# A change to a kernel

A Trainium2 kernel in raw Bass. Each change is traced through the code before it is run; then its result is given, and at the end why.

## The inputs

From the reference program:

~~~python
D_MODEL = 1024
BATCH = 1
SEQ = 512
DEPTH = 1
MIX_W = 1024
CONV_K = 3
CONV_GROUPS = 8
N_HEADS = 16
HEAD_DIM = 64
N_KV = 4
HPG = N_HEADS // N_KV
KV_W = N_KV * HEAD_DIM
L_CMP = 32
STRIDE_CMP = 16
CMP_HIDDEN = 128
L_SEL = 64
N_SEL_BLOCKS = 16
WINDOW = 512
Q_BLOCK = 16
CHUNK = 128
GM_GROUPS = 8
GM_GW = MIX_W // GM_GROUPS
N_BRANCH = 3
EPS = 1e-6
NEG = -1e30
A_OFF = 0
A_COLS = 4 * MIX_W
B_OFF = A_OFF + A_COLS
B_COLS = 2 * MIX_W + 6 * KV_W + 3 * N_HEADS
C_OFF = B_OFF + B_COLS
C_COLS = 3 * MIX_W
G_OFF = C_OFF + C_COLS
G_COLS = N_BRANCH * D_MODEL
IN_COLS = G_OFF + G_COLS
_first_inputs = first_inputs
_narrow_inputs = first_inputs
N_META = 16
BLOCK_Q = 128
SB_HEADS = 4
SP_HEADS = 4
IDX_HEADS = 8
IDX_DIM = 32
TOPK_MAX = 256
DF_HEADS = 4
N_BUCKETS = 32
MAX_DISTANCE = 128
N_BIAS_HEADS = SP_HEADS + DF_HEADS
D_FF = 2816
CONV_WIDTH = 3
NEG_INF = -1e30
SB_W = SB_HEADS * HEAD_DIM
SP_W = SP_HEADS * HEAD_DIM
DF_W = DF_HEADS * 2 * HEAD_DIM
D_IN = sum(SPLITS)
def setup_inputs(seed=0):
    out = dict(first_inputs(seed))
    for name, value in second_inputs(seed + 1).items():
        if name != "x":
            out[name + "_2"] = value
    for name, value in third_inputs(seed + 2).items():
        if name != "x":
            out[name + "_3"] = value
    return out
def setup_inputs(seed=0):
    import zlib
    import numpy as np
    out = dict(_drawn_inputs(seed))
    spreads = {}
    factors = {'lam_k1_2': 4.607,
     'norm_mix_g_3': 2.684,
     'fox_q_norm_g_3': 2.842,
     'fox_k_norm_g_3': 10.315,
     'conv_norm_g_3': 4.849,
     'conv_norm_b_3': 12.338,
     'norm_ffn_g_3': 3.605,
     'ffn_dw_b_3': 2.993}
    for name, (base, spread) in spreads.items():
        noise = np.random.default_rng([zlib.crc32(name.encode()), seed]).standard_normal(out[name].shape)
        drawn = base * np.exp(spread * noise) if base else spread * noise
        out[name] = __import__('jax').numpy.asarray(drawn.astype(out[name].dtype))
    for name, factor in factors.items():
        out[name] = (out[name] * factor).astype(out[name].dtype)
    return out
~~~

## The kernel

This version passes the check below. Parts that the changes do not touch are left out, as marked.

~~~python
# ... lines 1 to 3 stand in the diff
import concourse.bass as bass
from concourse import mybir
F32 = mybir.dt.float32
F32R = mybir.dt.float32r
ALU = mybir.AluOpType
ACT = mybir.ActivationFunctionType
AX_X = mybir.AxisListType.X
P = 128
D = 1024
KT = D // P
S = 512
META = 16
T2 = META + S
HD = 64
# ... lines 18 to 21 left out
MIX = 1024
NH, NKV = 16, 4
N_CMP = (S - 32) // 16 + 1
# ... lines 25 to 29 left out
HG = 4
HG_V = 96
CH = 64
CONV_W = 31
OFF = 512
TAB = OFF + P
LINE = 64
class Chain:
    def __init__(self, eng, done, base=0):
        self.eng, self.done, self.base, self.n = eng, done, base, 0
# ... lines 40 to 51 left out
class Halves:
    def __init__(self, hi, lo):
        self.hi, self.lo = hi, lo
    def tile(self, t, T, rows=P):
        return self.hi[0:rows, t, 0:T], self.lo[0:rows, t, 0:T]
class WeightStream:
    def __init__(self, nc, ctx, stream):
# ... lines 59 to 98 left out
        cols = slice(half * w, (half + 1) * w)
# ... lines 100 to 105 left out
def home(nc, name, shape, dtype=F32, tight=False):
    size = 4 * math.prod(shape[1:])
    with ExitStack() as ctx:
        tensor = ctx.enter_context(nc.sbuf_tensor(f"{name}_{nc.next_id()}", shape, dtype))
        if 0 < size % LINE <= LINE // 2 and not tight:
            ctx.enter_context(nc.sbuf_tensor(f"gap_{nc.next_id()}", [P, LINE // 8], F32))
        yield tensor
@contextmanager
def phase(nc, run=None):
    sems = [] if run is None else run.sems
    with ExitStack() as ctx:
        def sem(name):
            sems.append(nc.alloc_semaphore(f"{name}_{nc.next_id()}"))
            return sems[-1]
        def sbuf(name, shape, dtype=F32, tight=False):
            return ctx.enter_context(home(nc, name, shape, dtype, tight))
        def psum(name, shape):
            return ctx.enter_context(nc.psum_tensor(f"{name}_{nc.next_id()}", shape, F32))
# ... lines 124 to 129 left out
    def __init__(self, nc, block, sems):
        self.block, self.sems = block, sems
        self.arrived = nc.alloc_semaphore(f"arrived_{nc.next_id()}")
        self.sems.append(self.arrived)
        self.edges, self.dense = 0, None
# ... lines 135 to 139 left out
    def lanes(self, order, lanes, lead=0):
        dense = lanes[0] if isinstance(lanes[0], Dense) else None
        assert not lead or (dense is not None and self.dense is not None and lead <= 2 * KT)
        for _ in range(lead):
# ... lines 144 to 175 left out
        self.dense = dense
# ... lines 177 to 184 left out
    slots, fetches = 0, False
    def sp(self, sp):
        return iter(())
    def pe(self, pe):
        return iter(())
    def act(self, act):
        return iter(())
    def dve(self, dve):
        return iter(())
    def pool(self, pool):
        return iter(())
def paced(*spans):
    marks = []
    for lane, (weights, begin, end) in enumerate(spans):
# ... lines 199 to 203 left out
def ahead(dense, lead):
    first = sum(dense.weights[:lead])
    return -first / (sum(dense.weights) - first)
# ... lines 207 to 210 left out
        for _ in program:
# ... lines 212 to 236 left out
    def __init__(self, at, opens, closes, ks, products, act=None, dve=None, store=None, act_after=0, dve_after=0):
        self.at, self.opens, self.closes, self.ks, self.products = at, opens, closes, ks, products
        self.act, self.dve, self.store, self.act_after, self.dve_after = act, dve, store, act_after, dve_after
class Dense(Lane):
    def __init__(self, sem, psum, ws, units, chunks, banks=2, abreast=1, acc=None):
        self.ws, self.units, self.banks, self.abreast = ws, units, banks, abreast
# ... lines 243 to 246 left out
        self.slots = sum(unit.ks for unit in units) + 1
        self.weights = [1] * self.slots
        assert sum(len(unit.opens) for unit in units) == chunks == sum(unit.closes for unit in units)
        late, self.cuts, self.open_units = [], [], 0
        for unit in units:
# ... lines 252 to 255 left out
        for u, unit in enumerate(units):
# ... lines 257 to 259 left out
        for unit in units:
            self.open_units += not unit.closes
            self.done.append(self.open_units)
    def turn(self, k, unit):
        return k == min(1, unit.ks - 1)
    def wait_products(self, eng, u):
        unit = self.units[u]
# ... lines 267 to 278 left out
    def sp(self, sp):
        def finish(u):
            if self.units[u].store is not None:
                for v in range(max(0, u - 1), u + 1):
                    self.wait_unit(sp, v)
                self.units[u].store(sp)
        for u, unit in enumerate(self.units):
# ... lines 286 to 297 left out
        for u, unit in enumerate(self.units):
# ... lines 299 to 311 left out
    def pe(self, pe):
        for u, k in self.places():
            unit = self.units[u]
            if k == 0:
                for c in unit.opens:
                    self.ws.ready(pe, self.first, c)
                if u >= self.banks:
                    self.wait_unit(pe, u - self.banks)
# ... lines 320 to 327 left out
    def act(self, act):
        def finish(u):
            if self.units[u].act is not None:
                self.wait_products(act, u)
                self.wait_taken(act, u, self.units[u].act_after)
                self.units[u].act(act, self.acc[:, u % self.banks]).then_inc(self.taken[u % self.banks], 1)
        for u, unit in enumerate(self.units):
            for k in range(unit.ks):
                if self.turn(k, unit):
                    for c in self.cuts[u]:
                        self.ws.round(act, self.first, c + AHEAD)
                if k == min(3, unit.ks - 1) and u >= 1:
                    finish(u - 1)
                yield
        finish(len(self.units) - 1)
        for c in self.late:
            self.ws.round(act, self.first, c + AHEAD)
        yield
    def dve(self, dve):
        def finish(u):
            if self.units[u].dve is not None:
                self.wait_products(dve, u)
                self.wait_taken(dve, u, self.units[u].dve_after)
                self.units[u].dve(dve, self.acc[:, u % self.banks]).then_inc(self.taken[u % self.banks], 1)
        for u, unit in enumerate(self.units):
            for k in range(unit.ks):
                if k == min(3, unit.ks - 1) and u >= 1:
                    finish(u - 1)
                yield
        finish(len(self.units) - 1)
        yield
def three_products(pe, out, left, right, start, stop):
    pe.matmul(out, left[0], right[0], start=start, stop=False)
    pe.matmul(out, left[0], right[1], start=False, stop=False)
    return pe.matmul(out, left[1], right[0], start=False, stop=stop)
def feature_units(ws, at, source, n, w, act=None, dve=None, store=None, ready=None, act_after=0, dve_after=0):
    def unit(half):
        cols = slice(half * w, (half + 1) * w)
# ... lines 366 to 377 left out
def token_units(ws, at, source, tok, act, ready=None):
    nt = (tok + P - 1) // P
    def unit(t):
        rows = min(P, tok - t * P)
        cols = slice(t * P, t * P + rows)
# ... lines 383 to 395 left out
class HeadNorm(Lane):
    def __init__(self, sem, sbuf, psum, k, A, heads, dim, n, w, rows=P, gains=None):
        self.k, self.A, self.heads, self.dim, self.n, self.w, self.rows, self.gains = k, A, heads, dim, n, w, rows, gains
        self.per = max(1, P // dim)
        self.select = k.half_select if self.per == 2 else k.select
        self.groups = self.per * len(heads)
# ... lines 402 to 407 left out
        self.scale = sbuf("scale", [self.groups, n * w])
        self.sums = psum("sums", [P, n, 512])
        self.wide = psum("wide", [P, n, 512])
        self.slots = 2 * len(heads) + 4
        self.weights = [1] * self.slots
# ... lines 413 to 417 left out
        for i, (tile, _) in enumerate(self.heads):
# ... lines 419 to 428 left out
    def pe(self, pe):
# ... lines 430 to 438 left out
        for _ in range(4):
            yield
        rows_of = self.to_rows.rearrange("g a b -> g (a b)")
# ... lines 442 to 454 left out
        for _ in self.heads:
# ... lines 456 to 474 left out
class Part:
    def __init__(self, q, keys, table, values, gate=None, extra=None, penalty=None):
        self.q, self.keys, self.table, self.values = q, keys, table, values
        self.gate, self.extra, self.penalty = gate, extra, penalty
        self.nq, self.nk = q.shape[1], keys.shape[1]
        self.blocks = [(c, min(P, self.nk - c)) for c in range(0, self.nk, P)]
class PairAttend(Lane):
    ITEMS, TURN, WEIGH = 4, 3, 4
    def __init__(self, sem, sbuf, psum, k, groups, wide, longest, tables=None, score_sets=1):
        self.k, self.groups, self.tables, self.sets, self.longest = k, groups, tables, score_sets, longest
        self.items, self.of = [], []
# ... lines 486 to 489 left out
        N = len(self.items)
        self.last_of = [max(i for i in range(N) if self.of[i][0] == g) for g in range(len(groups))]
        self.at_once = [not joined and 2 * len(a.blocks) * a.nq <= 512 and len(set(kb for _, kb in a.blocks)) == 1 for a, _, joined in self.items]
        turns = [1 if joined or once else 2 for (_, _, joined), once in zip(self.items, self.at_once)]
        weights = [1 if joined else 2 for _, _, joined in self.items]
        self.weights_to = [sum(weights[:i]) for i in range(N + 1)]
        self.turns_to = [sum(turns[:i]) for i in range(N + 1)]
        self.penalties_to = [sum(part.penalty is not None for a, b, _ in self.items[:i] for part in (a, b)) for i in range(N + 1)]
        self.joined_to = [sum(joined for _, _, joined in self.items[:i]) for i in range(N + 1)]
        self.scores_ready, self.max_ready, self.exp_done = sem("scores_ready"), sem("max_ready"), sem("exp_done")
        self.row_inverted, self.weights_ready, self.turned = sem("row_inverted"), sem("weights_ready"), sem("turned")
        self.turned_read, self.weighted, self.out_read = sem("turned_read"), sem("weighted"), sem("out_read")
        self.biased, self.first_weighed, self.built = sem("biased"), sem("first_weighed"), sem("built")
        self.probs = sbuf("probs", [P, 2 * self.ITEMS, longest])
        self.bias_sum = sbuf("bias_sum", [P, longest]) if self.penalties_to[N] else None
        self.probs_t = sbuf("probs_t", [P, 4, 512])
        self.low = sbuf("low", [P, 2 * self.ITEMS, 1])
        self.row_sum = sbuf("row_sum", [P, 2 * self.ITEMS, 1])
        self.row_inv = sbuf("row_inv", [P, 2 * self.ITEMS, 1])
        self.scores = psum("scores", [P, 2 * score_sets, 1024 if wide else 512])
        self.turn = psum("turn", [P, 512])
        self.out_acc = psum("out_acc", [P, 512])
        self.slots = N + self.WEIGH + 1
        self.weights = [item[0].nk for item in self.items] + [P] * (self.WEIGH + 1)
# ... lines 514 to 529 left out
    def pe(self, pe):
        N = len(self.items)
# ... lines 532 to 570 left out
        for s in range(self.slots):
            turns = s - self.TURN if 0 <= s - self.TURN < N else None
# ... lines 573 to 581 left out
    def dve(self, dve):
        N = len(self.items)
        def invert(i):
            nq, at = self.items[i][0].nq, self.place(i, 0)
            dve.wait_ge(self.exp_done, 2 * i + 2)
            dve.reciprocal(self.row_inv[0:nq, at:at + 2, 0], self.row_sum[0:nq, at:at + 2, 0]).then_inc(self.row_inverted, 1)
        def lowest(i):
            n_biased = self.penalties_to[i]
            for m, part in ((0, self.items[i][0]), (1, self.items[i][1])):
                at, table = self.place(i, m), part.table
                if part.penalty is not None:
# ... lines 593 to 597 left out
                    table = self.bias_sum[0:part.nq, 0:part.nk]
# ... lines 599 to 605 left out
        def share(i):
# ... lines 607 to 615 left out
            else:
                for m, part in ((0, a), (1, b)):
                    gated = () if part.gate is None else (ALU.mult,)
                    dve.tensor_scalar(rows[m], rows[m], inv[m], part.gate, ALU.mult, *gated).then_inc(self.weights_ready, 1)
# ... lines 620 to 626 left out
    def act(self, act):
        N = len(self.items)
        def exponential(i, m):
            part, at = self.items[i][m], self.place(i, m)
            rows = self.probs[0:part.nq, at, 0:part.nk]
            act.wait_ge(self.max_ready, 2 * i + m + 1)
            act.activation(rows, rows, ACT.Exp, bias=self.low[0:part.nq, at, :], scale=-1.0,
                           accum_out=self.row_sum[0:part.nq, at, :]).then_inc(self.exp_done, 1)
        def read_turned(i, m):
            part, n = self.items[i][m], self.turns_to[i] + m
            act.wait_ge(self.turned, n + 1)
            if m == 0 and i >= 2:
                act.wait_ge(self.weighted, i - 1)
            rows = part.blocks[0][1]
            if self.at_once[i]:
                cols = len(part.blocks) * part.nq
                act.activation(self.probs_t[0:rows, 2 * (i % 2):2 * (i % 2) + 2, 0:cols], self.turn[0:rows, 0:2 * cols].rearrange("p (m c) -> p m c", m=2),
                               ACT.Copy).then_inc(self.turned_read, 1)
# ... lines 645 to 652 left out
            last.then_inc(self.turned_read, 1)
        for s in range(self.slots):
            turns = s - self.TURN if 0 <= s - self.TURN < N else None
            done = s - self.WEIGH - 1
            if done >= 0 and self.of[done][2]:
                g = self.of[done][0]
                out = self.groups[g][1]
                act.wait_ge(self.weighted, done + 1)
                act.activation(out, self.out_acc[:, 0:out.shape[1]], ACT.Copy).then_inc(self.out_read, 1)
            if turns is not None:
                read_turned(turns, 0)
            if s < N:
                exponential(s, 0)
            if turns is not None and self.two_turns(turns):
                read_turned(turns, 1)
# ... lines 668 to 673 stand in the diff
        order += [0] * (min(mark, slots) - done) + [1]
        done = min(mark, slots)
    return order + [0] * (slots - done)
class Norm(Lane):
    def __init__(self, sem, sbuf, k, A, source, T, n, w, ready, sums, wide, scale, cut=None, held=None, total=None):
        self.k, self.A, self.source, self.T, self.n, self.w, self.ready = k, A, source, T, n, w, ready
        self.sums, self.wide, self.scale, self.cut = sums, wide, scale, cut
# ... lines 681 to 689 left out
        self.slots = KT + 2
        self.weights = [1] * self.slots
# ... lines 692 to 696 left out
    def act(self, act):
        for t in range(KT):
# ... lines 699 to 704 left out
            if self.cut is not None:
                gain, halves = self.cut
                act.activation(halves.hi[:, t, 0:self.T], self.source(t), ACT.Copy, scale=gain(t)).then_inc(self.hi_done, 1)
# ... lines 708 to 762 left out
class Scaled(Lane):
    def __init__(self, sem, sbuf, source, gain, scale, halves, T):
        self.source, self.gain, self.scale, self.halves, self.T = source, gain, scale, halves, T
# ... lines 766 to 768 left out
        self.slots = KT + 1
        self.weights = [1] * self.slots
# ... lines 771 to 780 left out
    def act(self, act):
        for t in range(KT):
            act.wait_ge(self.scaled, t + 1)
            act.activation(self.halves.hi[:, t, 0:self.T], self.full[:, t % 4, :], ACT.Copy).then_inc(self.hi_done, 1)
            yield
        yield
# ... lines 787 to 797 left out
    def pool(self, pool):
        for t in range(KT):
            if t >= 2 and t % 2 == 0:
                self.rest(pool, t).then_inc(self.lo_even, 1)
            yield
        yield
class Residual(Lane):
    def __init__(self, sem, source, gain, scale, scale_ready, out):
        self.source, self.gain, self.scale, self.scale_ready, self.out = source, gain, scale, scale_ready, out
        self.scaled, self.even, self.odd = sem("scaled"), sem("even"), sem("odd")
        self.slots = KT
        self.weights = [1] * self.slots
# ... lines 810 to 821 left out
    def pool(self, pool):
        for t in range(KT):
            if t % 2 == 1:
                self.add(pool, t).then_inc(self.odd, 1)
            yield
class Down(Lane):
    def __init__(self, sem, up, ws, source, out):
        self.up, self.ws, self.source, self.out = up, ws, source, out
        self.per = -(-FFT // KT)
# ... lines 831 to 833 left out
        self.slots = KT * self.per + 1
        self.weights = [1] * self.slots
# ... lines 836 to 844 left out
    def pool(self, pool):
        for i, c, at in self.chunks():
            self.ws.rest(pool, self.first, at + AHEAD)
            yield
        yield
    def act(self, act):
        for i, c, at in self.chunks():
            self.ws.round(act, self.first, at + AHEAD)
            yield
        yield
# ... lines 855 to 887 left out
        self.k, self.ws, self.h, self.n, self.w, self.conv_w, self.conv_b = k, ws, h, n, w, conv_w, conv_b
        self.factor, self.hidden, self.T, self.ahead = factor, hidden, n * w, n * w - S
# ... lines 890 to 897 left out
        self.slots = FFT
        self.weights = [1] * self.slots
# ... lines 900 to 941 left out
        T, n, w, ahead = self.T, self.n, self.w, self.ahead
# ... lines 943 to 962 left out
def feed_forward(nc, run, k, A, ws, conv_w, conv_b, h, x, n, w, scale, lead, next_norm=None):
# ... lines 964 to 976 left out
def halves_of(nc, ctx, name, tiles, T, room=0):
# ... lines 978 to 981 left out
        self.k, self.A, self.ws, self.b, self.const, self.out, self.w = k, A, ws, b, const, out, w
# ... lines 983 to 994 left out
        self.scale = sbuf("scale", [4, 2, w // 4])
# ... lines 996 to 998 left out
        self.slots = 2 * KT + 4
        self.weights = [1] * self.slots
# ... lines 1001 to 1019 left out
        for part in range(2):
# ... lines 1021 to 1066 left out
        for _ in range(KT - 1):
# ... lines 1068 to 1138 left out
class GateScale(Lane):
    def __init__(self, sem, opening):
        self.opening, self.gate_done = opening, sem("gate_done")
        self.slots = KT + 2
        self.weights = [1] * self.slots
# ... lines 1144 to 1159 left out
class Rests(Lane):
    def __init__(self, sem, tiles, ready):
        self.tiles, self.wait, self.done = tiles, ready, sem("done")
        self.slots = len(tiles)
        self.weights = [1] * self.slots
    def pool(self, pool):
        for i, (full, hi, lo) in enumerate(self.tiles):
            self.wait(pool, i)
            pool.tensor_tensor(lo, full, hi.bitcast(F32), ALU.subtract).then_inc(self.done, 1)
            yield
    def ready(self, eng, i):
        eng.wait_ge(self.done, i + 1)
def conv_units(sem, sbuf, k, ws, h, y):
# ... lines 1173 to 1183 left out
    def tile(i):
        u = i % 2
        def keep(act, piece, acc):
            return act.activation(xin[:, u, :], acc, ACT.Copy)
# ... lines 1188 to 1201 left out
        def finish(dve, piece, acc):
# ... lines 1203 to 1206 left out
            return dve.tensor_copy(y.tile(i, S)[0], z[:, u, :])
        return (feature_units(ws, 4 * i, h, 1, S, act=keep) + feature_units(ws, 4 * i + 1, h, 1, S, dve=gated, dve_after=1)
                + feature_units(ws, 4 * i + 2, h, 1, S, act=open_output, dve=taps) + feature_units(ws, 4 * i + 3, h, 1, S, dve=finish))
# ... lines 1210 to 1217 stand in the diff
        self.pos = sbuf("pos", [P, 2, 16])
        self.w2 = sbuf("w2", [P, 2, P])
        self.pos_term = sbuf("pos_term", [P, 2])
        self.by_row = sbuf("by_row", [P, 2, 16, P])
        self.halved, self.rows_summed = sem("halved"), sem("rows_summed")
        self.hidden = sbuf("hidden", [P, 2, NKV * N_CMP])
# ... lines 1224 to 1233 left out
    def pe(self, pe):
# ... lines 1235 to 1248 left out
        pe.matmul(self.out[:, 0, 0:NKV * N_CMP], self.w2[:, 0, :], self.hidden[:, 0, :], start=True, stop=True).then_inc(self.out_ready, 1)
# ... lines 1250 to 1256 left out
    def dve(self, dve):
# ... lines 1258 to 1262 left out
            yield
        self.copy_pos(dve, 1)
# ... lines 1265 to 1274 stand in the diff
        rows = self.by_row[:, a]
        dve.wait_ge(self.loaded, 48)
# ... lines 1277 to 1283 left out
    def act(self, act):
        for slot in range(11):
            if slot in (5, 10):
                a = slot // 5 - 1
                act.wait_ge(self.pos_copied, a + 1)
                act.activation(self.hidden[:, a, :], self.acc[:, a, 0:NKV * N_CMP], ACT.Silu, bias=self.pos_term[:, a:a + 1]).then_inc(self.hidden_done, 1)
            yield
class Distances(Lane):
    slots, weights, fetches = 2, [1, 1], True
    def __init__(self, sem, k, A, distance, distance_cmp, gates, build, ready):
        self.k, self.A, self.distance, self.distance_cmp, self.gates, self.build, self.ready = k, A, distance, distance_cmp, gates, build, ready
        self.loaded, self.hidden, self.built = sem("loaded"), sem("hidden"), sem("built")
# ... lines 1296 to 1299 left out
    def pool(self, pool):
        pool.wait_ge(self.loaded, 32)
        self.build(pool, 0).then_inc(self.built, 1)
        yield
    def dve(self, dve):
        yield
        self.ready(dve)
        first = self.gates[:, 0, 0:3 * NH:3]
        dve.tensor_scalar(first, first, self.k.sees_cmp, None, ALU.mult).then_inc(self.hidden, 1)
        yield
class SiluCut(Lane):
    def __init__(self, sem, o, z, out):
        self.o, self.z, self.out = o, z, out
        self.opened, self.full_done, self.hi_done, self.lo_even, self.lo_odd = (
            sem("opened"), sem("full_done"), sem("hi_done"), sem("lo_even"), sem("lo_odd"))
        self.slots = KT + 2
        self.weights = [1] * self.slots
    def act(self, act):
        for t in range(KT + 1):
            if t < KT:
                act.activation(self.z[:, t, :], self.z[:, t, :], ACT.Silu).then_inc(self.opened, 1)
            if t >= 1:
                act.wait_ge(self.full_done, t)
                act.activation(self.out.hi[:, t - 1, :], self.o[:, t - 1, :], ACT.Copy).then_inc(self.hi_done, 1)
# ... lines 1324 to 1344 left out
def gated_units(ws, at, h, source, gate, merged, opens, link, ready):
# ... lines 1346 to 1356 left out
    for i in range(KT):
        units += feature_units(ws, at + 2 * i + 2 if i < KT - 1 else at + 2 * KT - 1, source, 1, S, dve=combine(i), ready=ready if i == 0 else None,
                               dve_after=3 if 0 < i < KT - 1 else 2)
        if i + 2 < KT:
            units += feature_units(ws, at + 2 * i + 3, h, 1, S, act=open_gate(i + 2), act_after=1)
    return units
def sparse_mixer(nc, run, k, A, ws, b, const, halves, h, branch, merged):
    q = branch.enter_context(home(nc, "q", [P, KT, S], F32))
    z = merged
    y = q
# ... lines 1367 to 1374 stand in the diff
        def spread(copy, i, half, acc):
            rows = acc[half * HD:(half + 1) * HD, :]
            copy(kv[0:HD, 2 * i + half, :], rows)
            return copy(kv[HD:P, 2 * i + half, 0:S - 1], rows[:, 1:S])
# ... lines 1379 to 1382 left out
        with phase(nc, run) as (sem, sbuf_of, psum):
            opening = Opening(sem, sbuf_of, psum, k, A, ws, b, const, halves, S)
            units = [unit for i in range(KT) for unit in feature_units(ws, i, h, 1, S, act=query(i), ready=opening.ready if i == 0 else None)]
            units += [unit for i in range(NKV) for unit in feature_units(ws, KT + i, h, 1, S, act=first_half(i), dve=second_half(i))]
            dense = Dense(sem, psum, ws, units, KT + NKV, banks=3, abreast=3)
            gate = GateScale(sem, opening)
            order = [0] * opening.slots + [1 + lane for lane in paced((dense.weights, 0, 1), (gate.weights, 0, 0.9))]
            run.lanes(order, [opening, dense, gate])
            after_opening = dense
        keys = sbuf("keys_t", [P, 2 * NKV, S])
        v_tok = sbuf("v_tok", [P, S // P, 2 * NKV * HD])
        gates = sbuf("gates", [P, S // P, 3 * NH])
        distance = sbuf("distance", [P, TAB])
        distance_cmp = sbuf("distance_cmp", [P, 4 * N_CMP])
        table = sbuf("alibi", [P, 2, 2, TAB])
        table_cmp = sbuf("alibi_cmp", [P, 2, 2, 4 * N_CMP])
        slopes = [float(np.float32(2.0) ** np.float32(-8.0 * i / NH)) for i in range(1, NH + 1)]
        def build_tables(pool, pair):
# ... lines 1401 to 1412 left out
        def take(p):
            if p < 2:
                return lambda act, t, rows, acc: act.activation(v_tok[0:rows, t, p * 2 * P:(p + 1) * 2 * P], acc, ACT.Copy)
            return lambda act, t, rows, acc: act.activation(gates[0:rows, t, :], acc[:, 0:3 * NH], ACT.Sigmoid)
        with phase(nc, run) as (sem, sbuf_of, psum):
# ... lines 1418 to 1448 stand in the diff
    with home(nc, "y_hi", [P, KT, S], F32R) as hi, home(nc, "y_lo", [P, KT, S], F32R) as lo:
        out = Halves(hi, lo)
        with phase(nc, run) as (sem, sbuf, psum):
            gate, link = sbuf("gate", [P, 2, S]), sem("link")
            cut = SiluCut(sem, o, z, out)
            dense = Dense(sem, psum, ws, gated_units(ws, 0, h, lambda t: out.tile(t, S), gate, merged, True, link, cut.ready), 2 * KT)
            order = paced((dense.weights, 0, 1), (cut.weights, 0, 0.12))
            run.lanes(order, [dense, cut], 2 * KT)
class Mix(Lane):
    fetches = True
    def __init__(self, sem, sbuf, psum, A, v_tok, ready):
        self.A, self.v_tok, self.ready, self.chunks = A, v_tok, ready, S // P
        self.loaded, self.masked, self.var_ready, self.root_done = sem("loaded"), sem("masked"), sem("var_ready"), sem("root_done")
        self.link, self.normed, self.mixed_ready, self.done = sem("link"), sem("normed"), sem("mixed_ready"), sem("done")
# ... lines 1463 to 1471 left out
    def group(self, g):
        return self.v_tok[:, :, g * P:(g + 1) * P]
# ... lines 1474 to 1527 left out
class Gated(Lane):
    def __init__(self, sem, tiles, factor, ready):
        self.tiles, self.factor, self.ready = tiles, factor, ready
        self.done = sem("done")
        self.slots = KT
        self.weights = [1] * self.slots
# ... lines 1534 to 1541 left out
def gmlp_mixer(nc, run, k, A, ws, h, y):
    chunks, pairs = S // P, MIX // (2 * P)
    with phase(nc, run) as (sem, sbuf, psum):
        v_tok = sbuf("v_tok", [P, chunks, MIX])
# ... lines 1546 to 1625 left out
OUT = META - 4
T_OUT = T2 - OUT
# ... lines 1628 to 1779 left out
        def copy_out(u):
            head, half = self.units[u]
            rows = slice((head % 2) * HD, (head % 2) * HD + HD)
            act.wait_ge(self.weighed, u + 1)
            act.activation(self.qm[rows, SB_Q + head // 2, half * W2:(half + 1) * W2], self.out[rows, 0:W2], ACT.Copy).then_inc(self.out_copied, 1)
# ... lines 1785 to 1876 left out
    def keys_of(self, t):
        return min((t + 1) * P, T2)
# ... lines 1879 to 1924 left out
            def part(t, extra=0):
                return self.scores[0:ROWS2[t], t - t0, 0:self.keys_of(t) + extra]
# ... lines 1927 to 2050 left out
    def __init__(self, sem, sbuf, gates, first, n, w, ring=2, tiles=None):
        self.gates, self.first, self.n, self.w, self.ring = gates, first, n, w, ring
        self.stored = [sem(f"stored{i}") for i in range(ring)]
        self.tiles = sbuf("gate_tiles", [P, ring, n * w]) if tiles is None else tiles
        self.chunks = 0
# ... lines 2056 to 2058 left out
        def act(act, half, acc):
            if half == 0 and c >= ring:
                act.wait_ge(self.stored[c % ring], 16 * (c // ring))
            return act.activation(self.tiles[:, c % ring, half * self.w:(half + 1) * self.w], acc, ACT.Copy)
# ... lines 2063 to 2071 left out
    def __init__(self, store):
        self.store = store
        self.slots, self.weights = 1, [1]
# ... lines 2075 to 2078 left out
    def __init__(self, sem, tiles, pool_every=3):
        self.tiles, self.pool_every = tiles, pool_every
        self.hi_done, self.lo_dve, self.lo_pool = sem("hi_done"), sem("lo_dve"), sem("lo_pool")
        self.slots = len(tiles) + 1
        self.weights = [1] * self.slots
# ... lines 2084 to 2230 left out
        def keep(name, shape):
            return ctx.enter_context(home(nc, name, shape))
# ... lines 2233 to 2299 left out
def second_block(nc, k, A, ws, b, scratch):
# ... lines 2301 to 2304 left out
    with run_of(nc) as run, ExitStack() as ctx:
# ... lines 2306 to 2324 left out
        lead = ctx.enter_context(nc.psum_tensor(f"lead_{nc.next_id()}", [P, 2, 512], F32))
# ... lines 2326 to 2372 left out
FQ, FK, FF, FOX_TILES = 0, 3, 6, 7
# ... lines 2374 to 2377 left out
CONV_TILES = 2
# ... lines 2379 to 2533 left out
        def copy_out(head):
            act.wait_ge(self.out_ready, head + 1)
            act.activation(self.hq[0:HG_V, head, :], self.out[0:HG_V, :], ACT.Copy).then_inc(self.out_copied, 1)
# ... lines 2537 to 2749 left out
    def __init__(self, sem, heads, gates, ready):
        self.heads, self.gates, self.ready = heads, gates, ready
        self.gated = sem("gated")
        self.slots = HG
        self.weights = [1] * self.slots
# ... lines 2755 to 2868 left out
def third_mixer(nc, run, block, k, A, ws, b, x, halves, gates):
# ... lines 2870 to 2873 left out
    with ExitStack() as ctx:
        def keep(name, shape, where=ctx):
            return where.enter_context(home(nc, name, shape))
# ... lines 2877 to 2939 left out
            def part(head):
                rows = slice((head % 2) * HD, (head % 2) * HD + HD)
                return Part(fox[rows, FQ + head // 2, cols], fox[rows, FK + head // 2, 0:nk], k.causal[:, OFF - t * P:OFF - t * P + nk],
                            [v_tok[:, j, FV + head * HD:FV + (head + 1) * HD] for j in range(t + 1)],
                            extra=(fox_rows[rows, head * P:(head + 1) * P], forgotten[rows, 0:nk]))
# ... lines 2945 to 2959 left out
        lead = block.enter_context(nc.psum_tensor(f"lead_{nc.next_id()}", [P, 2, 512], F32))
# ... lines 2961 to 3013 left out
    def __init__(self, vec, places):
        self.vec, self.places = vec, places
# ... lines 3016 to 3020 left out
    def one(self, name, i=0):
        a = self.places[name][0] + i
        return self.vec[:, a:a + 1]
class Buffers:
    def __init__(self, x, scale):
        self.x, self.scale = x, scale
def build(nc, A, out, vec_places, const_places, scratch):
    with ExitStack() as ctx:
        def sbuf(name, shape):
            return ctx.enter_context(nc.sbuf_tensor(name, shape, F32))
# ... lines 3031 to 3196 left out
~~~

## The check

Each version is built for the chip and then run in the instruction-level simulator with its race detector on. The run must end, and the outputs must be finite and agree with the reference within bounds. A version can fail by a data race, a semaphore race, a deadlock, NaN or inf, wrong values, a read of memory that it has not written, or a refusal by the build. The simulator fills memory that was never written with NaN and refuses most reads of bytes that still belong to an earlier tile. The race detector takes semaphore waits and drains, with what follows from them, as order. Queue order serves between TensorE's matmuls and transposes, except in the row-tile case below; on another engine it does not order a compute instruction's write after an earlier compute instruction's read, whatever the distance. It also counts as data races, when nothing orders them, two engines on one PSUM bank and 32-partition quadrant, reads included; two matmuls from different row tiles of one tiling mode into one bank and quadrant; and two Pool instructions in which different Q7 cores both read or both write the same 16 partitions, the cores being counted from each operand's start partition. A wait on an engine's compute instruction covers its earlier compute instructions. Most reads of SBUF or PSUM bytes last written under another tensor's name are refused, padding included.

## Change 1, to the kernel above

~~~diff
--- before.py
+++ after.py
@@ -1,3 +1,4 @@
+import itertools
 import math
 from contextlib import ExitStack, contextmanager
 import numpy as np
@@ -668,6 +669,189 @@
             if s < N:
                 exponential(s, 1)
             yield
+class BatchAttend(Lane):
+    SETS, TURN, WEIGH = 3, 2, 3
+    PARTS, STATS = 4, 6
+    CMP, CMP_TURN = P, P + 2 * 32
+    def __init__(self, sem, sbuf, psum, k, q, y, k_blk, v_blk, keys, v_tok, gates, table, table_cmp, build):
+        self.k, self.q, self.y, self.k_blk, self.v_blk, self.keys, self.v_tok = k, q, y, k_blk, v_blk, keys, v_tok
+        self.gates, self.table, self.table_cmp, self.build = gates, table, table_cmp, build
+        self.T = S // P
+        self.batches = [(pair, t) for pair in range(NH // 2) for t in range(self.T)]
+        self.N = len(self.batches)
+        self.turns = [1 + len(self.units(b)) for b in range(self.N)]
+        self.turns_to = [sum(self.turns[:b]) for b in range(self.N + 1)]
+        self.scores_ready, self.max_ready, self.exp_done = sem("scores_ready"), sem("max_ready"), sem("exp_done")
+        self.row_inverted, self.weights_ready, self.turned = sem("row_inverted"), sem("weights_ready"), sem("turned")
+        self.turned_read, self.weighted, self.out_read = sem("turned_read"), sem("weighted"), sem("out_read")
+        self.cmp_read, self.built, self.cleared = sem("cmp_read"), sem("built"), sem("cleared")
+        self.probs = sbuf("probs", [P, self.SETS, self.PARTS, S])
+        self.probs_cmp = sbuf("probs_cmp", [P, self.SETS, P])
+        self.probs_t = sbuf("probs_t", [P, self.PARTS, S])
+        self.cmp_t = sbuf("cmp_t", [P, P])
+        self.low = sbuf("low", [P, self.SETS, self.STATS])
+        self.row_sum = sbuf("row_sum", [P, self.SETS, self.STATS])
+        self.row_inv = sbuf("row_inv", [P, self.SETS, self.STATS])
+        self.scores = psum("scores", [P, self.PARTS, 512])
+        self.turn = psum("turn", [P, 512])
+        self.out = psum("out", [P, 512])
+        self.subs = [max(1, len(self.units(s - self.TURN))) if 0 <= s - self.TURN < self.N else 1 for s in range(self.N + self.WEIGH + 1)]
+        self.slots = sum(self.subs)
+        self.weights = [1] * self.slots
+    def keys_of(self, b):
+        return (self.batches[b][1] + 1) * P
+    def group(self, b):
+        return 2 * self.batches[b][0] // (NH // NKV)
+    def units(self, b):
+        per = max(1, 512 // self.keys_of(b))
+        return [range(a, min(a + per, self.PARTS)) for a in range(0, self.PARTS, per)]
+    def cols(self, b):
+        t = self.batches[b][1]
+        return slice(t * P, (t + 1) * P)
+    def rows_of(self, b, stat):
+        if stat < self.PARTS:
+            return self.probs[:, b % self.SETS, stat, 0:self.keys_of(b)]
+        return self.probs_cmp[:, b % self.SETS, 32 * (stat - self.PARTS):32 * (stat - self.PARTS) + N_CMP]
+    def one(self, of, b, stat):
+        return of[:, b % self.SETS, stat:stat + 1]
+    def pool(self, pool):
+        pool.memset(self.probs_cmp[:, :, :], 0.0).then_inc(self.cleared, 1)
+        for s, subs in enumerate(self.subs):
+            n = (s - 1) // self.T + 1
+            if s >= 1 and (s - 1) % self.T == 0 and n < NH // 2:
+                if n >= 2:
+                    pool.wait_ge(self.max_ready, self.STATS * self.T * (n - 1))
+                self.build(pool, n).then_inc(self.built, 1)
+            for _ in range(subs):
+                yield
+    def pe(self, pe):
+        def scores(b):
+            pair, g, nk = self.batches[b][0], self.group(b), self.keys_of(b)
+            for kind in range(2):
+                if b >= 1:
+                    pe.wait_ge(self.max_ready, self.STATS * (b - 1) + 2 * kind + 2)
+                for m in range(2):
+                    rows = slice(m * HD, (m + 1) * HD)
+                    pe.matmul(self.scores[:, 2 * kind + m, 0:nk], self.q[rows, pair, self.cols(b)], self.keys[rows, kind * NKV + g, 0:nk],
+                              start=True, stop=True).then_inc(self.scores_ready, 1)
+            if b >= 1:
+                pe.wait_ge(self.max_ready, self.STATS * b)
+            pe.matmul(self.out[:, self.CMP:self.CMP + 64], self.q[:, pair, self.cols(b)], self.k_blk[:, g, :], start=True, stop=True
+                      ).then_inc(self.scores_ready, 1)
+        def turn_cmp(b):
+            pe.wait_ge(self.weights_ready, self.STATS * b + self.STATS)
+            if b >= 1:
+                pe.wait_ge(self.cmp_read, b)
+            pe.transpose(self.out[:, self.CMP_TURN:self.CMP_TURN + P], self.probs_cmp[:, b % self.SETS, :], self.k.ident).then_inc(self.turned, 1)
+        def turn(b, u):
+            nk = self.keys_of(b)
+            if b >= 1 or u >= 1:
+                pe.wait_ge(self.turned_read, self.turns_to[b] - b + u)
+            for n, part in enumerate(self.units(b)[u]):
+                for c in range(0, nk, P):
+                    last = pe.transpose(self.turn[:, n * nk + c:n * nk + c + P], self.probs[:, b % self.SETS, part, c:c + P], self.k.ident)
+            last.then_inc(self.turned, 1)
+        def weigh(b):
+            g, units = self.group(b), self.units(b)
+            pe.wait_ge(self.cmp_read, b + 1)
+            if b >= 1:
+                pe.wait_ge(self.out_read, b)
+            pe.matmul(self.out[:, 0:P], self.v_blk[:, g, :], self.cmp_t[:, :], start=True, stop=False)
+            pe.wait_ge(self.turned_read, self.turns_to[b + 1] - (b + 1))
+            blocks = self.keys_of(b) // P
+            for kind in range(2):
+                c = (kind * NKV + g) * HD
+                for n in range(blocks):
+                    for m in range(2):
+                        last = pe.matmul(self.out[m * HD:(m + 1) * HD, 0:P], self.v_tok[:, n, c:c + HD], self.probs_t[:, 2 * kind + m, n * P:(n + 1) * P],
+                                         start=False, stop=kind == 1 and n == blocks - 1)
+            last.then_inc(self.weighted, 1)
+        for s, subs in enumerate(self.subs):
+            b = s - self.TURN
+            if 0 <= s - self.WEIGH < self.N:
+                weigh(s - self.WEIGH)
+            if s < self.N:
+                scores(s)
+            if 0 <= b < self.N:
+                turn_cmp(b)
+            for u in range(subs):
+                if 0 <= b < self.N:
+                    turn(b, u)
+                yield
+    def dve(self, dve):
+        def lowest(b, stat):
+            pair, t = self.batches[b]
+            nk = self.keys_of(b)
+            if stat < self.PARTS:
+                score, bias = self.scores[:, stat, 0:nk], self.table[:, pair % 2, stat % 2, OFF - t * P:OFF - t * P + nk]
+                dve.wait_ge(self.scores_ready, 5 * b + stat + 1)
+            else:
+                m = stat - self.PARTS
+                score, bias = self.out[:, self.CMP + 32 * m:self.CMP + 32 * m + N_CMP], self.table_cmp[:, pair % 2, m, t * N_CMP:(t + 1) * N_CMP]
+                dve.wait_ge(self.scores_ready, 5 * b + 5)
+            if stat == 0:
+                if t == 0 and pair >= 1:
+                    dve.wait_ge(self.built, pair)
+                if b == 0:
+                    dve.wait_ge(self.cleared, 1)
+                if b >= self.SETS:
+                    dve.wait_ge(self.turned, self.turns_to[b - self.SETS + 1])
+            dve.tensor_tensor_reduce(self.rows_of(b, stat), score, bias, 1.0, 3e38, ALU.add, ALU.min, self.one(self.low, b, stat)
+                                     ).then_inc(self.max_ready, 1)
+        def invert(b):
+            dve.wait_ge(self.exp_done, self.STATS * (b + 1))
+            dve.reciprocal(self.row_inv[:, b % self.SETS, :], self.row_sum[:, b % self.SETS, :]).then_inc(self.row_inverted, 1)
+            dve.wait_ge(self.row_inverted, b + 1)
+        def share(b, stat):
+            pair, t = self.batches[b]
+            head, kind = 2 * pair + stat % 2, (1 + stat // 2) % 3
+            rows = self.rows_of(b, stat)
+            dve.tensor_scalar(rows, rows, self.one(self.row_inv, b, stat), self.gates[:, t, 3 * head + kind:3 * head + kind + 1], ALU.mult, ALU.mult
+                              ).then_inc(self.weights_ready, 1)
+        def read_cmp(b):
+            dve.wait_ge(self.turned, self.turns_to[b] + 1)
+            if b >= 1:
+                dve.wait_ge(self.weighted, b)
+            dve.tensor_copy(self.cmp_t[:, :], self.out[:, self.CMP_TURN:self.CMP_TURN + P]).then_inc(self.cmp_read, 1)
+        for s, subs in enumerate(self.subs):
+            if s < self.N:
+                for stat in range(self.STATS):
+                    lowest(s, stat)
+            if 0 <= s - self.TURN < self.N:
+                read_cmp(s - self.TURN)
+            if 1 <= s <= self.N:
+                invert(s - 1)
+                for stat in range(self.STATS):
+                    share(s - 1, stat)
+            for _ in range(subs):
+                yield
+    def act(self, act):
+        def exponential(b, stat):
+            rows = self.rows_of(b, stat)
+            act.wait_ge(self.max_ready, self.STATS * b + stat + 1)
+            act.activation(rows, rows, ACT.Exp, bias=self.one(self.low, b, stat), scale=-1.0, accum_out=self.one(self.row_sum, b, stat)
+                           ).then_inc(self.exp_done, 1)
+        def read_turned(b, u):
+            nk, unit = self.keys_of(b), self.units(b)[u]
+            act.wait_ge(self.turned, self.turns_to[b] + u + 2)
+            if u == 0 and b >= 1:
+                act.wait_ge(self.weighted, b)
+            act.activation(self.probs_t[:, unit[0]:unit[-1] + 1, 0:nk], self.turn[:, 0:len(unit) * nk].rearrange("p (m c) -> p m c", m=len(unit)),
+                           ACT.Copy).then_inc(self.turned_read, 1)
+        def copy_out(b):
+            act.wait_ge(self.weighted, b + 1)
+            act.activation(self.y[:, self.batches[b][0], self.cols(b)], self.out[:, 0:P], ACT.Copy).then_inc(self.out_read, 1)
+        for s, subs in enumerate(self.subs):
+            b = s - self.TURN
+            stats = iter(range(self.STATS) if s < self.N else ())
+            for u in range(subs):
+                if u == 0 and 0 <= s - self.WEIGH < self.N:
+                    copy_out(s - self.WEIGH)
+                if 0 <= b < self.N:
+                    read_turned(b, u)
+                for stat in itertools.islice(stats, self.STATS if u == subs - 1 else -(-self.STATS // subs)):
+                    exponential(s, stat)
+                yield
 def spliced(slots, marks):
     order, done = [], 0
     for mark in marks:
@@ -1210,8 +1394,9 @@
     return [unit for i in range(KT) for unit in tile(i)], rests, dense_of
 class Compress(Lane):
     fetches = True
-    def __init__(self, sem, sbuf, psum, k, A, kv, k_cmp, v_cmp):
-        self.k, self.A, self.kv, self.k_cmp, self.v_cmp = k, A, kv, k_cmp, v_cmp
+    def __init__(self, sem, sbuf, psum, k, A, kv, k_blk, v_blk):
+        self.k, self.A, self.kv, self.k_blk, self.v_blk = k, A, kv, k_blk, v_blk
+        self.cleared = sem("cleared")
         self.loaded, self.hidden_ready, self.pos_copied = sem("loaded"), sem("hidden_ready"), sem("pos_copied")
         self.hidden_done, self.out_ready, self.copied = sem("hidden_done"), sem("out_ready"), sem("copied")
         self.w1 = sbuf("w1", [P, 2, 16, P])
@@ -1265,10 +1450,20 @@
         yield
         yield
         dve.wait_ge(self.out_ready, 1)
-        dve.tensor_copy(self.k_cmp[:, :], self.out[:, 0, 0:NKV * N_CMP]).then_inc(self.copied, 1)
+        dve.wait_ge(self.cleared, 2)
+        by_group = self.out[:, 0, 0:NKV * N_CMP].rearrange("p (g n) -> p g n", g=NKV)
+        for m in range(2):
+            rows = slice(m * HD, (m + 1) * HD)
+            dve.tensor_copy(self.k_blk[rows, :, 32 * m:32 * m + N_CMP], by_group[rows]).then_inc(self.copied, 1)
         yield
         dve.wait_ge(self.out_ready, 2)
-        dve.tensor_copy(self.v_cmp[0:N_CMP, :], self.out[0:N_CMP, 1, 0:NKV * HD]).then_inc(self.copied, 1)
+        by_group = self.out[0:N_CMP, 1, 0:NKV * HD].rearrange("p (g d) -> p g d", g=NKV)
+        for m in range(2):
+            dve.tensor_copy(self.v_blk[32 * m:32 * m + N_CMP, :, m * HD:(m + 1) * HD], by_group).then_inc(self.copied, 1)
+        yield
+    def pool(self, pool):
+        pool.memset(self.k_blk[:, :, :], 0.0).then_inc(self.cleared, 1)
+        pool.memset(self.v_blk[:, :, :], 0.0).then_inc(self.cleared, 1)
         yield
     def sum_rows(self, dve, a):
         chain = Chain(dve, self.halved, 4 * a)
@@ -1367,8 +1562,8 @@
     with ExitStack() as ctx:
         def sbuf(name, shape):
             return ctx.enter_context(home(nc, name, shape))
-        k_cmp = sbuf("k_cmp", [P, NKV * N_CMP])
-        v_cmp = sbuf("v_cmp", [N_CMP, NKV * HD])
+        k_blk = sbuf("k_blk", [P, NKV, 64])
+        v_blk = sbuf("v_blk", [P, NKV, P])
         kv = merged
         def query(i):
             return lambda act, piece, acc: act.activation(q[:, i, :], acc, ACT.Copy, scale=Q_SCALE)
@@ -1418,31 +1613,15 @@
             units = [unit for i in range(NKV) for unit in feature_units(ws, i, h, 1, S, act=even_keys(i), dve=odd_keys(i))]
             units += [unit for p in range(3) for unit in token_units(ws, NKV + 2 * p, h, S, take(p))]
             dense = Dense(sem, psum, ws, units, NKV + 6)
-            compressed = Compress(sem, sbuf_of, psum, k, A, kv, k_cmp, v_cmp)
+            compressed = Compress(sem, sbuf_of, psum, k, A, kv, k_blk, v_blk)
             distances = Distances(sem, k, A, distance, distance_cmp, gates, build_tables, lambda dve: dense.wait_unit(dve, NKV + 2 * (S // P)))
             run.dense = after_opening
             run.lanes(paced((dense.weights, 0, 1), (compressed.weights, 0.2, 0.95), ([1, 1], 0, 1.9)), [dense, compressed, distances], 2 * KT)
         with phase(nc, run) as (sem, sbuf_of, psum):
-            groups = []
-            for pair in range(NH // 2):
-                g = 2 * pair // (NH // NKV)
-                for t in range(S // P):
-                    cols = slice(t * P, (t + 1) * P)
-                    def part(m, kind):
-                        head, rows = 2 * pair + m, slice(m * HD, (m + 1) * HD)
-                        gate = gates[:, t, 3 * head + kind:3 * head + kind + 1]
-                        if kind == 0:
-                            return Part(q[rows, pair, cols], k_cmp[rows, g * N_CMP:(g + 1) * N_CMP], table_cmp[:, pair % 2, m, t * N_CMP:(t + 1) * N_CMP],
-                                        [v_cmp[0:N_CMP, g * HD:(g + 1) * HD]], gate=gate)
-                        c = ((kind - 1) * NKV + g) * HD
-                        return Part(q[rows, pair, cols], keys[rows, (kind - 1) * NKV + g, 0:(t + 1) * P], table[:, pair % 2, m, OFF - t * P:TAB],
-                                    [v_tok[:, b, c:c + HD] for b in range(t + 1)], gate=gate)
-                    groups.append(([(part(0, kind), part(1, kind), False) for kind in range(3)], y[:, pair, cols]))
-            per = 3 * (S // P)
             def keep(i):
                 return lambda act, piece, acc: act.activation(z[:, i, :], acc, ACT.Copy)
             dense = Dense(sem, psum, ws, [unit for i in range(KT) for unit in feature_units(ws, i, h, 1, S, act=keep(i))], KT)
-            attention = PairAttend(sem, sbuf_of, psum, k, groups, False, S, tables=(build_tables, [per * n for n in range(NH // 2)]), score_sets=2)
+            attention = BatchAttend(sem, sbuf_of, psum, k, q, y, k_blk, v_blk, keys, v_tok, gates, table, table_cmp, build_tables)
             run.lanes(paced((dense.weights, ahead(dense, 2 * KT), 1), (attention.weights, 0, 1)), [dense, attention], 2 * KT)
     gated_output(nc, run, ws, h, y, z, merged)
 def gated_output(nc, run, ws, h, o, z, merged):
~~~

### Trace

1. Hunks, in order.
   - `import itertools` is added.
   - `BatchAttend` is new. PSUM: `scores` [P,4,512], `turn` and `out` [P,512]. SBUF: `probs`, `probs_cmp`, `probs_t`, `cmp_t`, and `low`/`row_sum`/`row_inv`. It has twelve semaphores, with work on PE, DVE, ACT and Pool.
   - `Compress` takes `k_blk`, `v_blk` and a `cleared` semaphore. Its DVE copies become two per half, and a `pool` with two memsets is added.
   - `sparse_mixer` allocates `k_blk` [P,4,64] and `v_blk` [P,4,128] in place of `k_cmp`, `v_cmp`.
   - The attention phase drops its `groups` and builds `BatchAttend` instead of `PairAttend`.

2. PSUM space. `scores` takes 4 banks, `turn` 1, `out` 1 and `Dense` with `banks=2` takes 2 of 512 columns, which is 8 of 8. The removed `PairAttend` with `score_sets=2` and `wide` False took 4 + 1 + 1 as well, so the fit is unchanged.
   SBUF: `probs` goes from 8·512·4 = 16 KiB to 12·512·4 = 24 KiB. The rest grows by a few KiB. The full total cannot be formed from the printed lines.

3. `Compress`. Are the zeros of `k_blk` and `v_blk` written before the copies? `dve.wait_ge(self.cleared, 2)` precedes the first copy and covers both memsets. k rows 0:64 go to columns 0:31 and rows 64:128 to columns 32:63. v rows 0:31 go to partitions 0:31 and 32:63, at columns 0:64 and 64:128. The padding is zeros under the same tensor names, so the K=128 matmuls read only written bytes.

4. `probs_cmp` padding. Pool clears all of it, and `dve.wait_ge(self.cleared, 1)` at b = 0 orders the first DVE write after the memset. PE transposes only after `weights_ready`, which follows that wait. Columns 31 and 63:128 stay zero, so `cmp_t` is finite and `v_blk` rows beyond 63 multiply zeros by zeros.

5. Reuse of the three sets. For b = 3, `lowest(3, 0)` waits `turned >= turns_to[1]`. For t = 0, nk = 128, `per` = 4, there is one unit and `turns[0]` = 2, so the wait is 2: the compressed turn and the one unit of batch 0. PE issues both at slot 2, before slot 3. The set is free, and no cycle arises here.

6. Accumulation in `weigh`. The first matmul has `start=True` over columns 0:128 on all partitions, and the following ones have `start=False`. The other `start=True` writes into this bank, `scores`' fifth product and `turn_cmp`, cannot fall between them, since `weigh` contains no yield and PE keeps program order. The sums are kept.

7. Waiting cycle? At slot 2, PE's `turn_cmp(0)` needs `weights_ready >= 6`, from `share(0, 0..5)`, which DVE issues in its slot 1 after `invert(0)` waits `exp_done >= 6`. ACT issues those exponentials in slot 0. At slot 3, `weigh(0)` needs `cmp_read >= 1` from DVE slot 2 and `turned_read >= 1` from ACT slot 2. Every need points to an earlier slot or an earlier step of the same slot, so it drains.

8. Now the `out` bank. [P,512] fp32 is 2048 bytes, one bank, and it holds three regions: 0:128 (weighed), 128:192 (compressed scores) and 192:320 (turned compressed weights). PE writes all three, DVE reads the second and third, and ACT reads the first. The Trainium skill's PSUM page says that two engines in the same bank and quadrant collide even on disjoint columns, so each pair needs an order.

9. Pair `weigh` against DVE. `weigh(0)` at slot 3 waits `cmp_read >= 1`. DVE issues `read_cmp(0)` in slot 2, after `lowest(2, 0..5)`, so that wait covers the DVE reads of batch 2. ACT's previous copy is covered by `out_read >= b`. This pair is ordered.

10. Pair `turn_cmp` against `lowest(·, 4)` and `lowest(·, 5)`. At slot 2, PE issues `scores(2)`, whose fifth product writes `self.out[:, self.CMP:self.CMP + 64]` and raises `scores_ready` to 15. DVE's `lowest(2, 4)` waits `5 * b + 5` = 15 and reads `self.out[:, 128:159]`.
    PE goes straight on, with no yield, to `turn_cmp(0)`. Its waits are `weights_ready >= 6`, and none on `cmp_read`, as b = 0. Does `weights_ready >= 6` come after `lowest(2, 4)`? It is raised by `share(0, 5)`, which DVE issues in slot 1, before any `lowest(2, ·)`. Nothing makes PE wait for `max_ready` 17 or 18. The transpose into `out[:, 192:320]`, all 128 partitions, is unordered with DVE's reads of columns 128:159 and 160:191 in the same bank.

11. A middle trip, s = 10: `turn_cmp(8)` waits `weights_ready >= 54` (share(8) in DVE slot 9) and `cmp_read >= 8` (read_cmp(7) in slot 9). Both precede `lowest(10, 4)` in slot 10. The gap recurs. At s = 31 `turn_cmp(29)` has it for the last time; at s = 32 there are no scores.

12. Pair `copy_out` against PE. At slot 3, `weigh(0)` raises `weighted` to 1, and ACT then reads `self.out[:, 0:P]`. PE continues to `scores(3)`, whose fifth product waits only `max_ready >= 18`, from `lowest(2, 5)`. That count was already reached before `weigh(0)`, through the `cmp_read` wait. `out_read >= 1` is first awaited by `weigh(1)` in slot 4. So PE's write of columns 128:192 and its `turn_cmp(1)` are unordered with ACT's read. `lowest(3, 4)` on DVE likewise reads the bank with no order against `copy_out(0)`.

13. Could the dense lane close either gap? `BatchAttend.pe` yields only inside `for u in range(subs)`, after `turn_cmp`, so no dense wait stands between `weigh(0)`, `scores(3)` and `turn_cmp(1)`, or between `scores(2)` and `turn_cmp(0)` on PE. The gap stays open on every interleaving.

14. The other banks: `scores` writes wait on `max_ready` per pair of banks, and `turn` writes wait on `turned_read`. Both hold.

15. Ranking. The earliest fault is PE's `turn_cmp(0)` against DVE's `lowest(2, 4)` and `lowest(2, 5)` in the `out` bank. `copy_out(0)` against the fifth product of `scores(3)` follows one slot later. Neither depends on values, and no refusal, deadlock or unwritten read is seen before them. The forecast is a PSUM bank conflict reported as a data race.

Verdict before the run: it fails with a data race (chance of passing: 4 in 100).

### Result

The version failed with a data race.

~~~text
PsumBankConflict: PSUM bank conflict (core 0): PE WRITE(out_1547) and the earlier DVE READ(out_1547) both use PSUM bank 7, partitions 0-31, and nothing orders them: the earlier instruction is DVE instruction #136 and engine PE is only synchronized with DVE instructions through #125.
Prior Instruction I-3784 : DVE TENSOR_TENSOR_REDUCE_ADD_MIN wait:S[scores_ready_1523]>=15 out=[dt.float32@probs_cmp_1536_set+288:[[384, 128], [1, 31]], dt.float32@low_1539_set+17:[[18, 128], [1, 1]]] in=[dt.float32@out_1547_set+160:[[512, 128], [1, 31]], dt.float32@alibi_cmp_848_set+186:[[496, 128], [1, 31]], 300000000000000000000000000000000000000, 1] isa_opcode=174 verify=True op_name=TENSOR_TENSOR_REDUCE_ADD_MIN rd1_en=True subdim=0 shape=CustomDveShape.TTSS imm2=0.0 row=2 perf_max=0 stateful=False 
Current Instruction I-1705 :  PE Matmult wait:S[weights_ready_1527]>=6 out=[dt.float32@out_1547_set+192:[[512, 128], [1, 128]]] in=[dt.float32@const_set+128:[[1217, 128], [1, 128]], dt.float32@probs_cmp_1536_set:[[384, 128], [1, 128]]] start_tensor_calc=True stop_tensor_calc=True is_transpose=True tile_size=(128, 128) tile_position=(0, 0)  update:S[turned_1528]++1
~~~

## Trying a fix

Step 10: PE's `turn_cmp(0)`, holding only `weights_ready` at 6, writes bank 7 beside `lowest(2, 5)`, DVE #136; PE knows DVE through #125. Wait there for `max_ready` of the newest scores. Step 12's `copy_out` gap needs `out_read` before the fifth product and the transpose.

~~~diff
--- before.py
+++ after.py
@@ -737,10 +737,14 @@
             if b >= 1:
                 pe.wait_ge(self.max_ready, self.STATS * b)
+            if b >= self.WEIGH:
+                pe.wait_ge(self.out_read, b - self.WEIGH + 1)
             pe.matmul(self.out[:, self.CMP:self.CMP + 64], self.q[:, pair, self.cols(b)], self.k_blk[:, g, :], start=True, stop=True
                       ).then_inc(self.scores_ready, 1)
         def turn_cmp(b):
             pe.wait_ge(self.weights_ready, self.STATS * b + self.STATS)
+            pe.wait_ge(self.max_ready, self.STATS * min(b + self.TURN + 1, self.N))
             if b >= 1:
                 pe.wait_ge(self.cmp_read, b)
+                pe.wait_ge(self.out_read, b)
             pe.transpose(self.out[:, self.CMP_TURN:self.CMP_TURN + P], self.probs_cmp[:, b % self.SETS, :], self.k.ident).then_inc(self.turned, 1)
         def turn(b, u):
~~~

At slot 2 the transpose waits for `max_ready` 18, which follows `lowest(2, 5)`; from slot 3 the fifth product waits for `copy_out`, and the `min` with `self.N` keeps the count reachable once scores end. Each new wait needs only PE work already issued in that slot, so no cycle is seen. The `out_read` wait in `turn_cmp` serves the last slots without scores. What remains is a later fault that the first one hid, in left-out lines or in values. Chance of passing: 83 in 100.

The patched version passed the check.

The run confirms the added waits as a whole; no run tested the `out_read` ones alone, and the patched version was not run on a chip. It cures the fault by ordering the accesses to `out`. "needs only PE work already issued in that slot" is false: `lowest` also waits for `turned` from earlier slots and for Pool's `built`. By the code, one `out_read` wait after `weigh` could replace the two added ones; that was not run.

## Why change 1 failed

The deciding rule, in the check's statement and the Trainium skill's PSUM page, is that two engines may not be in one bank and quadrant at once, whatever the columns.

Before the change, the printed lines of `PairAttend` kept `scores`, `turn` and `out_acc` as separate PSUM tensors; in `BatchAttend` the compressed scores and their turned weights share `out` with the weighed sums.

By that page a collision on trn2 ends with status 1004 and mostly wrong read data, so the failing kernel's results on a chip can be wrong (not run).

The trace in hindsight. The forecast was right, by the real cause. Step 10 decided it: it names both reads, and the message reports the second of them.

The counts of step 11, with the last case at s = 31 for N = 32, and the 18 in step 12 hold when recounted.

Step 12's second fault, `copy_out(0)` against `scores(3)`, `turn_cmp(1)` and `lowest(3, 4)`, stands by the code but no run reported it. The patched version orders those accesses through `out_read`.

Step 2's two banks for `Dense` rested on left-out lines. The first run stopped at the conflict and could not settle step 7. The patched version ran to its end with waits only added, which bears out the claim of no deadlock.

To carry over. When two or more of PE, DVE and ACT use one PSUM bank and quadrant, check that every pair of accesses from different engines is ordered, directly or through a chain of waits, whatever the columns and reads against reads included; a wait for a write's own input can be satisfied before another engine's read of that bank is issued.
